# A change to a kernel

A Trainium2 kernel in Tile for eight cores. Each change is traced through the code before it is run; then its result is given, and at the end why.

## The inputs

From the reference program:

~~~python
D_MODEL = 1024
BATCH = 1
SEQ = 1024
DEPTH = 1
HEAD_DIM = 64
N_HEADS = D_MODEL // HEAD_DIM
N_HEADS_SB = N_HEADS // 2
N_HEADS_DIL = N_HEADS - N_HEADS_SB
D_SB = N_HEADS_SB * HEAD_DIM
D_DIL = N_HEADS_DIL * HEAD_DIM
D_IN = 3 * D_SB + 3 * D_DIL
D_FF = 2816
DILATED_PATTERNS = ((128, 1), (512, 4), (2048, 16))
BLOCK = 128
ROPE_THETA = 10000.0
RMS_EPS = 1e-6
HALF_STEP = 0.5
kernel_name = 'hybrid_stickbreak_dilated_macaron'
_drawn_inputs = setup_float32
def setup_float32(seed: int = 0) -> dict:
    key = jax.random.key(0)
    ks = jax.random.split(key, 16)
    def normal(k, shape, scale):
        return jax.random.normal(k, shape, jnp.float32) * scale
    def gain(k, shape):
        return 1.0 + 0.02 * jax.random.normal(k, shape, jnp.float32)
    dm, df = D_MODEL ** -0.5, D_FF ** -0.5
    return {
        'x': normal(ks[0], (BATCH, SEQ, D_MODEL), 1.0),
        'ffn1_norm': gain(ks[1], (DEPTH, D_MODEL)),
        'ffn1_w_gate': normal(ks[2], (DEPTH, D_MODEL, D_FF), dm),
        'ffn1_w_up': normal(ks[3], (DEPTH, D_MODEL, D_FF), dm),
        'ffn1_w_down': normal(ks[4], (DEPTH, D_FF, D_MODEL), df),
        'mix_norm': gain(ks[5], (DEPTH, D_MODEL)),
        'w_in': normal(ks[6], (DEPTH, D_MODEL, D_IN), dm),
        'sb_out_norm': gain(ks[7], (DEPTH, D_SB)),
        'dil_out_norm': gain(ks[8], (DEPTH, D_DIL)),
        'w_out': normal(ks[9], (DEPTH, D_MODEL, D_MODEL), dm),
        'ffn2_norm': gain(ks[10], (DEPTH, D_MODEL)),
        'ffn2_w_gate': normal(ks[11], (DEPTH, D_MODEL, D_FF), dm),
        'ffn2_w_up': normal(ks[12], (DEPTH, D_MODEL, D_FF), dm),
        'ffn2_w_down': normal(ks[13], (DEPTH, D_FF, D_MODEL), df),
        'final_norm': gain(ks[14], (D_MODEL,)),
    }
def setup_float32(seed=0):
    import zlib
    import numpy as np
    out = dict(_drawn_inputs(seed))
    spreads = {}
    factors = {'ffn1_norm': 5.052,
     'sb_out_norm': 5.703,
     'dil_out_norm': 5.956,
     'ffn2_norm': 8.0,
     'final_norm': 2.873}
    for name, (base, spread) in spreads.items():
        noise = np.random.default_rng([zlib.crc32(name.encode()), seed]).standard_normal(out[name].shape)
        drawn = base * np.exp(spread * noise) if base else spread * noise
        out[name] = jnp.asarray(drawn.astype(out[name].dtype))
    for name, factor in factors.items():
        out[name] = (out[name] * factor).astype(out[name].dtype)
    return out
def setup_inputs():
    return {k: jnp.asarray(v).astype(jnp.bfloat16) for k, v in setup_float32(0).items()}
~~~

## The kernel

This version passes the check below.

~~~python
import numpy as np
import ml_dtypes
import concourse.bass as bass
import concourse.tile as tile
from concourse import mybir
from concourse.libnrt import (
    PhysicalAddress,
    get_dma_mask_from_physical,
    logical_to_physical_core_id,
)
BF = mybir.dt.bfloat16
FP = mybir.dt.float16
F32 = mybir.dt.float32
I32 = mybir.dt.int32
ALU = mybir.AluOpType
ACT = mybir.ActivationFunctionType
AX = mybir.AxisListType
ENG = mybir.EngineType
GROUPS = [list(range(8))]
D, S, EPS = 1024, 1024, 1e-6
NK = 8
NM = 11
def input_shard_spec():
    return {
        "ffn1_w_gate": (None, None, "hbm"),
        "ffn1_w_up": (None, None, "hbm"),
        "ffn1_w_down": (None, "hbm", None),
        "ffn2_w_gate": (None, None, "hbm"),
        "ffn2_w_up": (None, None, "hbm"),
        "ffn2_w_down": (None, "hbm", None),
    }
def _tables():
    half = 32
    inv = 10000.0 ** (-np.arange(half, dtype=np.float64) / half)
    ang = np.arange(S, dtype=np.float64)[None, :] * inv[:, None]
    cos = np.concatenate([np.cos(ang)] * 2, 0)
    sin = np.concatenate([np.sin(ang)] * 2, 0)
    one = np.ones((64, S))
    cos = np.concatenate([one, cos], 0)
    sin = np.concatenate([0.0 * one, sin], 0)
    ql = np.arange(128)[:, None]
    u = np.arange(S)[None, :]
    d = 896 + ql - u
    c = ((d >= 0) & (d <= 128)).astype(int)
    c = c + ((d >= 0) & (d <= 512) & (d % 4 == 0)) + ((d >= 0) & (d % 16 == 0))
    lnc = np.where(c > 0, 8.0 * np.log(np.maximum(c, 1)), -1e30).astype(np.float32)
    kp = np.arange(128)[:, None]
    kk = np.arange(128)[None, :]
    fold = (kp % 64 == kk % 64).astype(np.float32) / 1024
    tri = -(kp >= kk).astype(np.float16)
    ones = -np.ones((128, 128), np.float16)
    big = (1024.0 * np.eye(128)).astype(np.float16)
    neg = np.where(kp >= kk, -60000.0, 0.0).astype(np.float16)
    perm = np.zeros((128, 128), np.float32)
    for a in range(32):
        perm[64 + a + 32, 64 + a] = -1.0
        perm[64 + a, 64 + a + 32] = 1.0
    blk = np.zeros((128, 128), np.float32)
    blk[:64, 0] = 1.0 / 512
    blk[64:, 1] = 1.0 / 512
    ident = np.eye(128, dtype=np.float32)
    h = np.concatenate([tri, ones, big, neg], 1)
    b = np.concatenate([ident, perm, blk], 1).astype(ml_dtypes.bfloat16)
    cs = np.concatenate([cos, sin], 1).astype(ml_dtypes.bfloat16)
    return h, b, cs, lnc, fold
def _route(arm, to_rank):
    rank = arm.logical % 8
    dst = logical_to_physical_core_id(arm.logical - rank + to_rank(rank), arm.node_id_4)
    mask = get_dma_mask_from_physical(int(arm) % 128, dst)
    return PhysicalAddress.from_phys(dst, node_id=arm.node_id_4), rank, mask
class Flag:
    def __init__(self):
        self.t = None
class Order:
    LAT = {"PE": 0.3, "ACT": 0.2, "DVE": 0.15, "POOL": 0.1}
    AGAIN = {"PE": 0.0, "ACT": 0.1, "DVE": 0.07, "POOL": 0.0}
    def __init__(self, slots):
        self.free = dict.fromkeys(self.LAT, 0.0)
        self.slots = {k: [0.0] * n for k, n in slots.items()}
        self.turn = dict.fromkeys(slots, 0)
        self.held = {k: [] for k in slots}
        self.tasks = []
        self.table = None
        self.now = 0.0
        self.cur = None
        self.mode = "F"
    @staticmethod
    def _mode(q):
        return q[3] if len(q) > 3 else "F"
    def spawn(self, gen, prio=5, at=None):
        t = {"g": gen, "r": self.now if at is None else at, "p": prio, "q": None, "end": 0.0}
        t["same"], t["eng"] = t["r"], None
        self.tasks.append(t)
        self._advance(t)
    def _advance(self, t):
        prev, self.cur = self.cur, t
        try:
            t["q"] = next(t["g"])
        except StopIteration:
            self.tasks.remove(t)
        self.cur = prev
    def set(self, flag, delay=0.0):
        flag.t = self.cur["r"] + delay
    def rel(self, tag):
        k = self.held[tag].pop(0)
        self.slots[tag][k] = self.cur["end"]
    def run(self):
        while self.tasks:
            moved = True
            while moved:
                moved = False
                for t in list(self.tasks):
                    if t not in self.tasks:
                        continue
                    q = t["q"]
                    if q[0] == "wait" and q[1].t is not None:
                        t["r"] = max(t["r"], q[1].t)
                        t["same"] = max(t["same"], q[1].t)
                        self._advance(t)
                        moved = True
            best = None
            for t in self.tasks:
                q = t["q"]
                if q[0] == "op":
                    st = max(t["same"] if q[1] == t["eng"] else t["r"], self.free[q[1]])
                    if q[1] == "ACT" and len(q) > 3 and q[3] != self.table:
                        st += 1.3
                elif q[0] == "acq":
                    k = self.turn[q[1]]
                    if self.slots[q[1]][k] is None:
                        continue
                    st = max(t["r"], self.slots[q[1]][k])
                else:
                    continue
                late = 0.12 * t["p"]
                if q[0] == "op" and q[1] == "PE" and self._mode(q) != self.mode:
                    late += 0.4
                key = (st + late, t["p"])
                if best is None or key < best[0]:
                    best = (key, st, t)
            assert best is not None, [t["q"] for t in self.tasks]
            _, st, t = best
            q = t["q"]
            if q[0] == "acq":
                k = self.turn[q[1]]
                self.slots_free = self.slots[q[1]][k]
                self.turn[q[1]] = (k + 1) % len(self.slots[q[1]])
                self.slots[q[1]][k] = None
                self.held[q[1]].append(k)
                t["r"] = max(t["r"], st)
                t["same"] = max(t["same"], self.slots_free)
            else:
                self.now = st
                e = st + q[2]
                self.free[q[1]] = e
                if q[1] == "PE":
                    if self._mode(q) != self.mode:
                        self.mode = self._mode(q)
                        self.free[q[1]] = e = e + 0.11
                elif len(q) > 3:
                    self.table = q[3]
                t["end"] = e
                t["r"] = e + self.LAT[q[1]]
                t["eng"], t["same"] = q[1], e + self.AGAIN[q[1]]
            self._advance(t)
def kernel(tc: tile.TileContext, ins: dict, outs: list) -> None:
    nc = tc.nc
    with (
        tc.sbuf_pool(name="const", bufs=1) as cp,
        tc.sbuf_pool(name="wts", bufs=1) as wp,
        tc.sbuf_pool(name="act", bufs=1) as ap,
        tc.psum_pool(name="ps", bufs=1) as ps,
    ):
        sh = {}
        for h in range(2):
            sh["rx1", h] = ap.tile([128, 512], BF, name=f"rx1_{h}")
            sh["rx3", h] = ap.tile([128, 512], BF, name=f"rx3_{h}")
            sh["xall", h] = ap.tile([128, 8, NK, 64], BF, name=f"xall_{h}")
            sh["oall", h] = ap.tile([128, 8, 64], BF, name=f"oall_{h}")
            sh["xa", h] = ap.tile([128, 2, NK, 64], BF, name=f"xa_{h}")
        with tc.collective(
            replica_groups=GROUPS, shared_outs=[t[:] for t in sh.values()], sems=12
        ) as cc:
            with tc.manual_schedule(
                engines={ENG.PE, ENG.Activation, ENG.DVE, ENG.Pool}
            ):
                _body(nc, tc, cc, ins, outs[0], cp, wp, ap, ps, sh)
def _body(nc, tc, cc, ins, out, cp, wp, ap, ps, sh):
    th, tb, tcs, tln, tfo = _tables()
    th_d = nc.inline_tensor(th, name="tab_h")
    tb_d = nc.inline_tensor(tb, name="tab_b")
    tcs_d = nc.inline_tensor(tcs, name="tab_cs")
    tln_d = nc.inline_tensor(tln, name="tab_ln")
    tfo_d = nc.inline_tensor(tfo, name="tab_fo")
    names = [(n, h) for n in ("rx1", "ag", "a2a", "x2", "rx3", "y") for h in range(2)]
    sem = dict(zip(names, cc.sems))
    pid = nc.sync.partition_id()
    oth = nc.s_assert_within(pid + 1 - (pid % 2) * 2, 0, 7)
    def hold(d, after):
        tc.add_manual_dep(
            d.ins, after.ins.name,
            mybir.DependencyInfo(mybir.DependencyClass.Sync, mybir.DependencyReason.DATA),
            reason="prefetch behind the exchange",
        )
    class Ffn:
        def __init__(self, pre):
            self.wg = wp.tile([128, NK, NM * 128], BF, name="wg", tag="wg")
            self.wu = wp.tile([128, NK, NM * 128], BF, name="wu", tag="wu")
            self.wd = wp.tile([128, NM, D], BF, name="wd", tag="wd")
            sg = ins[pre + "_w_gate"][0].rearrange("(k p) f -> p k f", p=128)
            su = ins[pre + "_w_up"][0].rearrange("(k p) f -> p k f", p=128)
            sd = ins[pre + "_w_down"][0].rearrange("(m p) d -> p m d", p=128)
            self.src = {"g": (self.wg, sg), "u": (self.wu, su), "d": (self.wd, sd)}
        def load(self, which, a, b, k0=0, k1=NK, eng=nc.sync):
            t, s = self.src[which]
            if which == "d":
                return eng.dma_start(out=t[:, a:b, :], in_=s[:, a:b, :])
            c = slice(a * 128, b * 128)
            return eng.dma_start(out=t[:, k0:k1, c], in_=s[:, k0:k1, c])
    xin = ins["x"][0]
    early = tc.sbuf_pool(name="early", bufs=1)
    pools = [early.__enter__()]
    xt = [pools[-1].tile([128, D], BF, name=f"xt{h}") for h in range(2)]
    def load_x(h):
        nc.sync.dma_start(out=xt[h][0:64, :], in_=xin[bass.ds(pid * 64 + h * 512, 64), :])
        nc.sync.dma_start(out=xt[h][64:128, :], in_=xin[bass.ds(oth * 64 + h * 512, 64), :])
    warm = cp.tile([128, 512], BF, name="warm")
    nc.vector.memset(warm[:], 0.0)
    dummy = cp.tile([128, 1], F32, name="dummy")
    nc.scalar.activation(dummy[:], warm[:, 0:1], ACT.Sqrt)
    f1 = Ffn("ffn1")
    load_x(0)
    tabb = cp.tile([128, 384], BF, name="tabb")
    nc.scalar.dma_start(out=tabb[:], in_=tb_d[:, :])
    ident, perm, blk = tabb[:, 0:128], tabb[:, 128:256], tabb[:, 256:258]
    graw1 = cp.tile([8, 128], BF, name="graw1")
    nc.scalar.dma_start(out=graw1[:], in_=ins["ffn1_norm"][0, :].rearrange("(k p) -> k p", p=128))
    f1.load("g", 0, 2, 0, 4, nc.scalar)
    load_x(1)
    f1.load("g", 0, 2, 4, 8)
    f1.load("u", 0, 2)
    f1.load("g", 2, 4)
    f1.load("u", 2, 4)
    graw = cp.tile([8, 128], BF, name="graw")
    for nm, c0 in (("sb_out_norm", 0), ("dil_out_norm", 64)):
        nc.sync.dma_start(
            out=graw[:, c0 : c0 + 64], in_=ins[nm][0, :].rearrange("(k p) -> k p", p=64)
        )
    for a, b in ((4, 6), (6, 8), (8, 11)):
        f1.load("g", a, b)
        f1.load("u", a, b)
    for a, b in ((0, 4), (4, 8), (8, 11)):
        f1.load("d", a, b)
    xp = []
    for h in range(2):
        t = ap.tile([128, 512], BF, name=f"xp{h}")
        for c in range(2):
            nc.sync.dma_start(
                out=t[64 * c : 64 * c + 64, :],
                in_=xin[bass.ds(pid * 64 + h * 512, 64), c * 512 : c * 512 + 512],
            )
        xp.append(t)
    wide = {}
    def wide_gain(nm, src):
        t = cp.tile([128, 512], BF, name="g_" + nm)
        for c in range(2):
            nc.sync.dma_start(
                out=t[64 * c : 64 * c + 64, :],
                in_=src[c * 512 : c * 512 + 512].unsqueeze(0).to_broadcast([64, 512]),
            )
        wide[nm] = t
    wide_gain("mix", ins["mix_norm"][0])
    fold = cp.tile([128, 128], F32, name="fold")
    nc.sync.dma_start(out=fold[:], in_=tfo_d[:, :])
    win = cp.tile([128, NK, 384], BF, name="win")
    win_src = ins["w_in"][0].rearrange("(k p) f -> p k f", p=128)
    for slot, grp in enumerate((0, 3, 1, 4, 2, 5)):
        nc.sync.dma_start(
            out=win[:, :, slot * 64 : slot * 64 + 64],
            in_=win_src[:, :, bass.ds(pid * 64 + grp * 512, 64)],
        )
    gain = cp.tile([128, 16], F32, name="gain")
    epst = cp.tile([128, 1], F32, name="epst")
    nc.gpsimd.memset(epst[:], EPS)
    nhalf = cp.tile([128, 1], F32, name="nhalf")
    nc.gpsimd.memset(nhalf[:], -0.5)
    qscale = cp.tile([128, 1], F32, name="qscale")
    nc.gpsimd.memset(qscale[0:64, :], 0.125)
    nc.gpsimd.memset(qscale[64:128, :], 1.0)
    first_half = (-7, 2)
    SLOTS = dict(g=2, u=2, c=2, o=1, e=1)
    od = Order(SLOTS | dict(w=4, p=2, pT=2))
    def pst(shape, dtype, name, tag):
        return ps.tile(shape, dtype, name=name, tag=tag, bufs=SLOTS[tag])
    def wt(shape, dtype, name, bufs=1):
        return ap.tile(shape, dtype, name=name, tag=name, bufs=bufs)
    def lt(shape, dtype, name, bufs=1):
        return pools[-1].tile(shape, dtype, name=name, tag=name, bufs=bufs)
    def flags(*names):
        return {(n, h): Flag() for n in names for h in range(2)}
    fl = flags(
        "xT", "hT", "hT2", "rx1", "own1", "xall", "q", "k", "v", "sps", "oall", "xa", "rx3", "own3"
    )
    def op(e, us, table=None):
        return ("op", e, us) if table is None else ("op", e, us, table)
    def wait(f):
        return ("wait", f)
    def acq(tag):
        return ("acq", tag)
    def act(cols):
        return 0.06 + cols * 0.00084
    def rstd(ss, n, name, tag=None):
        y = wt(list(ss.shape), F32, "y" + name)
        v = wt(list(ss.shape), F32, "v" + name)
        yield op("DVE", 0.07)
        nc.vector.tensor_scalar(v[:], ss, EPS, None, op0=ALU.add)
        yield op("POOL", 0.35 + 0.16 * ss.shape[1])
        nc.gpsimd.tensor_tensor(
            y[:], v[:], nhalf[:].to_broadcast(list(ss.shape)), op=ALU.pow
        )
        if tag:
            od.rel(tag)
        return y
    def rstd_act(ss, n, name, tag=None):
        y = wt(list(ss.shape), F32, "y" + name)
        yield op("ACT", 0.2, "sqrt")
        nc.scalar.activation(y[:], ss, ACT.Sqrt, scale=1.0 if tag else 1.0 / n, bias=epst[:])
        if tag:
            od.rel(tag)
        yield op("DVE", 0.07)
        nc.vector.reciprocal(y[:], y[:])
        return y
    def gate_up(f, rhs, hT, a, b, fast, tags, done, prio):
        c = b - a
        yield acq(tags[0])
        pg = pst([128, 4, 128], F32, "pg", tags[0])
        yield acq(tags[1])
        pu = pst([128, 4, 128], F32, "pu", tags[1])
        mid = Flag()
        for w, p in ((f.wg, pg), (f.wu, pu)):
            for m in range(c):
                yield op("PE", 0.53)
                for k in range(NK):
                    nc.tensor.matmul(
                        p[:, m, :], w[:, k, (a + m) * 128 : (a + m + 1) * 128], rhs(k),
                        start=(k == 0), stop=(k == NK - 1),
                    )
            if p is pg:
                od.set(mid)
        full = Flag()
        od.set(full)
        def evict():
            sg = wt([128, 4, 128], F32, "sg", bufs=2)
            yield wait(mid)
            if fast:
                yield op("ACT", act(c * 128), "silu")
                nc.scalar.activation(sg[:, :c, :], pg[:, :c, :], ACT.Silu)
                od.rel(tags[0])
                yield wait(full)
                yield op("DVE", 0.07 + c * 0.1)
                nc.vector.tensor_tensor(hT[:, a:b, :], sg[:, :c, :], pu[:, :c, :], op=ALU.mult)
                od.rel(tags[1])
            else:
                yield op("ACT", act(c * 128), "exp")
                nc.scalar.activation(sg[:, :c, :], pg[:, :c, :], ACT.Tanh, scale=0.5)
                yield op("DVE", 0.07 + c * 0.133)
                nc.vector.scalar_tensor_tensor(
                    sg[:, :c, :], sg[:, :c, :], 1.0, pg[:, :c, :], op0=ALU.add, op1=ALU.mult
                )
                od.rel(tags[0])
                yield wait(full)
                yield op("DVE", 0.07 + c * 0.133)
                nc.vector.tensor_tensor(hT[:, a:b, :], sg[:, :c, :], pu[:, :c, :], op=ALU.mult)
                od.rel(tags[1])
            if done is not None:
                od.set(done)
        od.spawn(evict(), prio, at=mid.t)
    last_down = [None]
    def down(f, hT, own):
        t0 = 0 if own else 64
        yield acq("c")
        po = pst([128, 512], F32, "pdn", "c")
        for m in range(NM):
            yield op("PE", 0.268, "C")
            for c in range(2):
                last_down[0] = nc.tensor.matmul(
                    po[64 * c : 64 * c + 64, :], hT[:, m, t0 : t0 + 64],
                    f.wd[:, m, c * 512 : c * 512 + 512], start=(m == 0), stop=(m == NM - 1),
                )
        return po
    def to_peer(dst, src, sm):
        inc = None
        for arm in tc.SwitchCoreId([ENG.Pool], n=128):
            pa, rank, mask = _route(arm, lambda r: r ^ 1)
            cc.remote_dma(
                dst, src, remote_sem=sm, pid=pa.pnc, routing_id=pa.rid, dma_engine_mask=mask
            )
            inc = mask.bit_count()
        cc.wait_inc(sm, inc, acquire=[dst])
    def send_partner(po, rx, sm, factor, flag):
        tx = wt([128, 512], BF, "tx")
        yield op("ACT", act(512))
        nc.scalar.activation(tx[:], po[:], ACT.Copy, scale=factor)
        od.rel("c")
        yield op("POOL", 1.0)
        to_peer(rx[:], tx[:], sm)
        od.set(flag, 1.0)
    def norm_of(x, name, by_act=False):
        ss = wt([128, 1], F32, "ss" + name)
        junk = wt([128, 512], BF, "junk")
        yield op("ACT", act(512) + 0.1)
        nc.scalar.activation(junk[:], x[:], ACT.Square, accum_out=ss[:])
        yield acq("e")
        pf = pst([128, 1], F32, "pf", "e")
        yield op("PE", 0.15)
        nc.tensor.matmul(pf[:], fold[:], ss[:], start=True, stop=True)
        return (yield from (rstd_act if by_act else rstd)(pf[:], D, name, "e"))
    def transposed(x, r, dst, g):
        xn = []
        for b in range(2):
            cols = slice(256 * b, 256 * b + 256)
            xn.append(wt([128, 256], BF, f"xn{b}"))
            yield op("DVE", 0.33)
            nc.vector.scalar_tensor_tensor(
                xn[b][:], x[:, cols], r[:], g[:, cols], op0=ALU.mult, op1=ALU.mult
            )
        yield acq("e")
        pt = pst([128, 4, 128], BF, "ptx", "e")
        for b in range(2):
            yield op("PE", 0.13)
            for c in range(2):
                nc.tensor.transpose(
                    pt[:, 2 * b + c, :], xn[b][:, c * 128 : c * 128 + 128], ident
                )
        to = dst.rearrange("p (H c) t -> p c H t", H=2)
        src = pt[:].rearrange("p c (H t) -> p c H t", H=2)
        other = Flag()
        def second():
            yield op("DVE", 0.2)
            nc.vector.tensor_copy(to[:, 2:4], src[:, 2:4])
            od.set(other)
        od.spawn(second(), -8, at=od.cur["r"])
        yield op("ACT", act(256))
        nc.scalar.copy(to[:, 0:2], src[:, 0:2])
        yield wait(other)
        od.rel("e")
    pwm = pst([128, 512], F32, "pwm", "o")
    for i in range(22):
        nc.tensor.matmul(pwm[:], warm[:, 0:128], warm[:], start=True, stop=True)
    def gains_in(src, c0, n):
        yield acq("e")
        gp = pst([128, 32], BF, "gp", "e")
        yield op("PE", 0.1)
        nc.tensor.transpose(gp[:, :n], src[:], ident[:n, :n])
        yield op("DVE", 0.1)
        nc.vector.tensor_copy(gain[:, c0 : c0 + n], gp[:, :n])
        od.rel("e")
    xT = [lt([128, NK, 128], BF, f"xT{h}") for h in range(2)]
    def first_norm(h):
        ss = wt([128, 2], F32, f"ss0{h}")
        s1 = wt([128, 1], F32, f"s10{h}")
        junk = wt([128, 512], BF, "junk")
        junkv = lt([128, 512], BF, "junkv", bufs=2)
        sq = Flag()
        def on_act():
            yield op("ACT", act(512) + 0.1)
            nc.scalar.activation(junk[:], xt[h][:, 0:512], ACT.Square, accum_out=ss[:, 0:1])
            od.set(sq)
        od.spawn(on_act(), h)
        yield op("DVE", 0.6)
        nc.vector.scalar_tensor_tensor(
            junkv[:], xt[h][:, 512:], 1.0, xt[h][:, 512:], op0=ALU.mult, op1=ALU.mult,
            accum_out=ss[:, 1:2],
        )
        yield wait(sq)
        yield op("DVE", 0.07)
        nc.vector.tensor_tensor(s1[:], ss[:, 0:1], ss[:, 1:2], op=ALU.add)
        r = yield from rstd_act(s1[:], D, f"a{h}")
        xn = lt([128, D], BF, "xn0", bufs=2)
        def half(c, done):
            cols = slice(512 * c, 512 * c + 512)
            yield op("DVE", 0.27)
            nc.vector.tensor_scalar(xn[:, cols], xt[h][:, cols], r[:], None, op0=ALU.mult)
            yield acq("c")
            pt = pst([128, 4, 128], BF, "pt0", "c")
            yield op("PE", 0.27)
            for k in range(4):
                nc.tensor.transpose(
                    pt[:, k, :], xn[:, (4 * c + k) * 128 : (4 * c + k + 1) * 128], ident
                )
            if c == 0:
                yield op("DVE", 0.6)
                nc.vector.tensor_tensor(
                    xT[h][:, 0:4, :], pt[:],
                    gain[:, 0:4].unsqueeze(2).to_broadcast([128, 4, 128]), op=ALU.mult,
                )
            else:
                yield op("ACT", 1.0)
                for k in range(4):
                    nc.scalar.activation(
                        xT[h][:, 4 + k, :], pt[:, k, :], ACT.Copy, scale=gain[:, 4 + k : 5 + k]
                    )
            od.rel("c")
            od.set(done)
        od.spawn(half(1, fl["xT", h]), h, at=od.cur["r"])
        yield from half(0, Flag())
    hT = [wt([128, NM, 128], BF, f"hT{h}") for h in range(2)]
    xr = [wt([128, 512], F32, f"xr_{h}") for h in range(2)]
    xnT = [wt([128, NK, 64], BF, f"xnT{h}") for h in range(2)]
    def finish_residual(h, po, src, rx, fac):
        base = wt([128, 512], F32, "base")
        yield op("DVE", 0.6)
        nc.vector.tensor_tensor(base[:], src[:], rx[:], op=ALU.add)
        yield op("DVE", 0.6)
        nc.vector.scalar_tensor_tensor(
            xr[h][:], po[:], fac, base[:], op0=ALU.mult, op1=ALU.add
        )
        od.rel("c")
    def first_chain(h, po):
        yield wait(fl["rx1", h])
        yield from finish_residual(h, po, xp[h], sh["rx1", h], 0.5)
        r = yield from norm_of(xr[h], f"m{h}")
        yield from transposed(xr[h], r, xnT[h][:], wide["mix"])
        yield op("POOL", 4.0)
        cc.remote_dma_broadcast_einops(
            sh["xall", h][:], xnT[h][:], remote_sem=sem["ag", h], repeat="R p k t -> S p R k t"
        )
        cc.wait_inc(sem["ag", h], 16, acquire=[sh["xall", h][:]])
        od.set(fl["xall", h], 1.0)
    late = {}
    def late_tables():
        tabh = cp.tile([128, 512], FP, name="tabh")
        ds = [nc.sync.dma_start(out=tabh[:], in_=th_d[:, :])]
        cs = cp.tile([128, 2 * S], BF, name="cs")
        ds.append(nc.sync.dma_start(out=cs[:], in_=tcs_d[:, :]))
        lnc = cp.tile([128, S], F32, name="lnc")
        ds.append(nc.sync.dma_start(out=lnc[:], in_=tln_d[:, :]))
        for d in ds:
            hold(d, last_down[0])
        late.update(tabh=tabh, cs=cs, lnc=lnc)
    def ffn1():
        def G(h, a, b, done=None):
            yield from gate_up(
                f1, lambda k: xT[h][:, k, :], hT[h], a, b, True, "gu", done, 4
            )
        def D(h):
            po = yield from down(f1, hT[h], False)
            od.spawn(send_partner(po, sh["rx1", h], sem["rx1", h], 0.5, fl["rx1", h]), -10,
                     at=od.cur["r"])
            po = yield from down(f1, hT[h], True)
            od.set(fl["own1", h])
            od.spawn(first_chain(h, po), -10, at=od.cur["r"])
        yield wait(fl["xT", 0])
        yield from G(0, 0, 2)
        yield wait(fl["xT", 1])
        yield from G(1, 0, 2)
        yield from G(0, 2, 4)
        yield from G(1, 2, 4)
        yield from G(0, 4, 8)
        yield from G(1, 4, 8)
        yield from G(0, 8, 11, fl["hT", 0])
        yield wait(fl["hT", 0])
        yield from D(0)
        late_tables()
        yield from G(1, 8, 11, fl["hT", 1])
        yield wait(fl["hT", 1])
        yield from D(1)
    f2 = None
    qT, kT, v, raw = [], [], [], {}
    mixer = tc.sbuf_pool(name="mixer", bufs=1)
    def open_mixer():
        early.__exit__(None, None, None)
        pools.append(mixer.__enter__())
        qT.extend(lt([128, 512], BF, f"qT{h}") for h in range(2))
        kT.append(lt([128, S], BF, "kT"))
        v.append(lt([128, 8, 128], BF, "v"))
    todo = []
    def prefetch_start():
        nonlocal f2
        f2 = Ffn("ffn2")
        wout = cp.tile([128, NK, D], BF, name="wout")
        wo = ins["w_out"][0].rearrange("(h r p) d -> r h p d", h=2, p=64)
        late["wout"] = wout
        cuts = ((0, 2), (2, 4), (4, 6), (6, 8), (8, 11))
        todo.extend((q,) for q in range(8))
        todo.extend((w, a, b, k, k + 4) for a, b in cuts for w in "gu" for k in (0, 4))
        todo.extend(("d", a, a + 1) for a in range(NM))
        late["wo"] = wo
    def prefetch(n, after):
        after = [after] * 3
        for _ in range(min(n, len(todo))):
            piece = todo.pop(0)
            if len(piece) > 1:
                d = f2.load(*piece)
            else:
                d = nc.sync.dma_start(
                    out=late["wout"][:, piece[0], :], in_=late["wo"][piece[0]]
                )
            hold(d, after[0])
            after = after[1:] + [d]
    def load_fgain():
        wide_gain("final", ins["final_norm"])
    scaled = Flag()
    def scale_wout():
        for q in range(8):
            w = late["wout"][:, q, :]
            if q % 2:
                yield op("DVE", 0.36)
                nc.vector.tensor_scalar(w, w, gain[:, 8 + q : 9 + q], None, op0=ALU.mult)
            else:
                yield op("ACT", act(1024))
                nc.scalar.activation(w, w, ACT.Copy, scale=gain[:, 8 + q : 9 + q])
        od.set(scaled)
    def rope(h, which, p):
        r_ = lt([128, 512], BF, "raw", bufs=2)
        yield op("ACT", act(512))
        nc.scalar.activation(
            r_[:], p[:], ACT.Copy, scale=qscale[:] if which == 0 else 1.0
        )
        od.rel("c")
        dst = qT[h][:] if which == 0 else kT[0][:, h * 512 : h * 512 + 512]
        yield acq("c")
        p = pst([128, 512], F32, "prp", "c")
        yield op("PE", 0.27)
        nc.tensor.matmul(p[:], perm, r_[:], start=True, stop=True)
        t1 = lt([128, 512], BF, "t1")
        t2 = lt([128, 512], BF, "t2")
        cs = late["cs"]
        yield op("DVE", 0.34)
        nc.vector.tensor_tensor(t1[:], r_[:], cs[:, h * 512 : h * 512 + 512], op=ALU.mult)
        yield op("DVE", 0.6)
        nc.vector.tensor_tensor(
            t2[:], p[:], cs[:, S + h * 512 : S + h * 512 + 512], op=ALU.mult
        )
        od.rel("c")
        yield op("DVE", 0.34)
        nc.vector.tensor_tensor(dst, t1[:], t2[:], op=ALU.add)
        od.set(fl["qk"[which], h])
    def v_rows(h, p):
        vT = lt([128, 512], BF, "vT", bufs=2)
        yield op("ACT", act(512))
        nc.scalar.activation(vT[:], p[:], ACT.Copy)
        od.rel("c")
        yield acq("e")
        pt = pst([128, 4, 128], BF, "pvt", "e")
        yield op("PE", 0.27)
        for t in range(4):
            nc.tensor.transpose(pt[:, t, :], vT[:, t * 128 : t * 128 + 128], ident)
        yield op("DVE", 0.34)
        nc.vector.tensor_copy(v[0][:, 4 * h : 4 * h + 4, :], pt[:])
        od.rel("e")
        od.set(fl["v", h])
    def qkv(h):
        yield wait(fl["xall", h])
        yield wait(fl["own1", 1])
        for which in range(3):
            yield acq("c")
            if h == 0 and which == 0:
                open_mixer()
            p = pst([128, 512], F32, "pqk", "c")
            first = None
            for k in range(NK):
                yield op("PE", 0.263)
                mm = nc.tensor.matmul(
                    p[:], win[:, k, 128 * which : 128 * which + 128], sh["xall", h][:, :, k, :],
                    start=(k == 0), stop=(k == NK - 1),
                )
                first = first or mm
            if which == 0:
                if h == 0:
                    prefetch_start()
                    prefetch(8, first)
                    wide_gain("ffn2", ins["ffn2_norm"][0])
                    prefetch(2, first)
                    od.spawn(scale_wout(), 0, at=od.cur["r"] + 5)
                else:
                    prefetch(len(todo), first)
                    load_fgain()
            od.spawn(rope(h, which, p) if which < 2 else v_rows(h, p), first_half[h], at=od.cur["r"])
    def sb_z(h, i):
        o = max(0, 128 * i - 512 * h)
        pz = pst([128, 512], F32, "pz", "u")
        nc.tensor.matmul(
            pz[:, o:], kT[0][0:64, 128 * i : 128 * i + 128], qT[h][0:64, o:],
            start=True, stop=True,
        )
        return pz, o
    def sb_mask(h, i, pz, o):
        if i >= 4 * h:
            nc.tensor.matmul(
                pz[:, o : o + 128], late["tabh"][:, 256:384], late["tabh"][:, 384:512],
                start=False, stop=False, skip_group_check=True,
            )
    sp, run, zms, pTs, ws = {}, {}, {}, {}, {}
    fr = {(h, i): Flag() for h in range(2) for i in range(8)}
    fs = {(h, i): Flag() for h in range(2) for i in range(8)}
    fw = {(h, i): Flag() for h in range(2) for i in range(8)}
    used = {i: Flag() for i in range(4)}
    read = {j: Flag() for j in range(4)}
    fz = [Flag() for _ in range(8)]
    fp = [Flag() for _ in range(8)]
    def softplus(h, i, pz, o):
        t = lt([128, 512], FP, f"sp{i}")
        sp[h, i] = t
        yield op("ACT", act(512 - o), "sp")
        nc.scalar.activation(t[:, o:], pz[:, o:], ACT.Softplus)
        od.rel("u")
        od.set(fs[h, i])
        if i == 0:
            od.set(fl["sps", h])
    def runs(h):
        last = 4 * h + 3
        od.set(fr[h, last])
        for i in range(last - 1, -1, -1):
            yield wait(fs[h, i + 1])
            on = max(0, 128 * (i + 1) - 512 * h)
            if i == last - 1:
                run[h, i] = (sp[h, last], on)
                od.set(fr[h, i])
                continue
            if h == 1 and i < 4:
                yield wait(used[i])
            rt = lt([128, 512], FP, f"run{i}")
            prev, po_ = run[h, i + 1]
            yield op("DVE", 0.07 + (512 - po_) * 0.00052)
            nc.vector.tensor_tensor(
                rt[:, po_:], sp[h, i + 1][:, po_:], prev[:, po_:], op=ALU.add
            )
            if on < po_:
                yield op("DVE", 0.1)
                nc.vector.tensor_copy(rt[:, on:po_], sp[h, i + 1][:, on:po_])
            run[h, i] = (rt, on)
            od.set(fr[h, i])
    def dl_max(h, j, piece, pd, c0, c1):
        if piece == 0:
            zms[j] = (
                lt([128, 128 * (j % 4 + 5)], F32, f"zm{j % 4}"),
                lt([128, 2], F32, f"m{j % 4}"),
                lt([128, 1], F32, f"mm{j % 4}"),
            )
        zm, m, mm = zms[j]
        l0 = (7 - j) * 128
        yield op("DVE", 0.07 + (c1 - c0) * 0.00104)
        nc.vector.tensor_tensor_reduce(
            zm[:, c0:c1], pd[:, : c1 - c0], late["lnc"][:, l0 + c0 : l0 + c1],
            1.0, -3.0e38, ALU.add, ALU.max, m[:, piece : piece + 1],
        )
        od.rel("g")
        if c1 == 128 * (j + 1):
            if piece == 1:
                yield op("DVE", 0.07)
                nc.vector.tensor_tensor(m[:, 0:1], m[:, 0:1], m[:, 1:2], op=ALU.max)
            yield op("DVE", 0.07)
            nc.vector.tensor_scalar(mm[:], m[:, 0:1], -0.125, None, op0=ALU.mult)
            od.set(fz[j])
    def scores(h):
        yield wait(fl["q", h])
        yield wait(fl["k", h])
        od.spawn(runs(h), first_half[h] - 1, at=od.cur["r"])
        last = 4 * h + 3
        for s in range(last + 1):
            i = last - s
            j, piece = (s, 0) if h == 0 else (4 + s // 2, s % 2)
            if h == 1 and i < 4:
                yield wait(used[i])
            if h == 1 and piece == 0:
                yield wait(read[j - 4])
            yield acq("u")
            yield acq("g")
            c0, c1 = 512 * piece, min(128 * (j + 1), 512 * piece + 512)
            w = 512 - max(0, 128 * i - 512 * h)
            yield op("PE", max(w, c1 - c0) * 0.00052, "R")
            pz, o = sb_z(h, i)
            pd = pst([128, 512], F32, "pd", "g")
            q0 = 128 * j - 512 * h
            nc.tensor.matmul(
                pd[:, : c1 - c0], qT[h][64:128, q0 : q0 + 128], kT[0][64:128, c0:c1],
                start=True, stop=True,
            )
            sb_mask(h, i, pz, o)
            od.spawn(softplus(h, i, pz, o), first_half[h] - 1, at=od.cur["r"])
            od.spawn(dl_max(h, j, piece, pd, c0, c1), first_half[h] - 1, at=od.cur["r"])
        for j in range(4 * h, 4 * h + 4):
            od.spawn(dl_row(h, j), first_half[h])
        od.spawn(sb_rows(h), first_half[h])
        od.spawn(values(h), first_half[h])
    def dl_row(h, j):
        yield wait(fl["sps", h])
        yield wait(fz[j])
        yield acq("p")
        n = 128 * (j + 1)
        zm, _, mm = zms[j]
        p = lt([128, S], BF, "p", bufs=2)
        den = lt([128, 1], F32, "den", bufs=4)
        yield op("ACT", act(n) + 0.2, "exp")
        nc.scalar.activation(
            p[:, :n], zm[:, :n], ACT.Exp, bias=mm[:], scale=0.125, accum_out=den[:]
        )
        if h == 0:
            od.set(read[j])
        yield op("DVE", 0.07)
        nc.vector.reciprocal(den[:], den[:])
        yield op("DVE", 0.07 + n * 0.0003)
        nc.vector.tensor_scalar(p[:, :n], p[:, :n], den[:], None, op0=ALU.mult)
        yield acq("c")
        pt = pst([128, 8, 128], BF, "ptd", "c")
        yield op("PE", 0.066 * (j + 1) + 0.05)
        for i in range(j + 1):
            nc.tensor.transpose(pt[:, i, :], p[:, i * 128 : i * 128 + 128], ident)
        od.rel("p")
        yield acq("pT")
        pT = lt([128, 8, 128], BF, "pT", bufs=2)
        yield op("DVE", 0.07 + n * 0.00052)
        nc.vector.tensor_copy(pT[:, : j + 1, :], pt[:, : j + 1, :])
        od.rel("c")
        pTs[j] = pT
        od.set(fp[j])
    def sb_rows(h):
        yield wait(fl["sps", h])
        for i in range(4 * h + 4):
            yield wait(fr[h, i])
            yield acq("w")
            yield acq("u")
            o = max(0, 128 * i - 512 * h)
            yield op("PE", (512 - o) * 0.00155 + 0.11, "R")
            pz, o = sb_z(h, i)
            sb_mask(h, i, pz, o)
            nc.tensor.matmul(
                pz[:, o:], late["tabh"][:, 0:128], sp[h, i][:, o:], start=False, stop=False,
                skip_group_check=True,
            )
            if (h, i) in run:
                rt, on = run[h, i]
                nc.tensor.matmul(
                    pz[:, on:], late["tabh"][:, 128:256], rt[:, on:], start=False, stop=False,
                    skip_group_check=True,
                )
            if h == 0:
                od.set(used[i])
            od.spawn(sb_exp(h, i, pz, o), first_half[h] - 1, at=od.cur["r"])
            if i >= 3:
                yield wait(fw[h, i - 3])
    def sb_exp(h, i, pz, o):
        w = lt([128, 512], BF, "w", bufs=4)
        yield op("ACT", act(512 - o), "exp")
        nc.scalar.activation(w[:, o:], pz[:, o:], ACT.Exp)
        od.rel("u")
        ws[h, i] = (w, o)
        od.set(fw[h, i])
    def values(h):
        yield wait(fl["v", h])
        yield acq("o")
        po = pst([128, 512], F32, "po", "o")
        n = 1 + h
        for s in range(4):
            sb = range(n * s, n * s + n)
            j = 4 * h + s
            for i in sb:
                yield wait(fw[h, i])
            yield wait(fp[j])
            a, b = [], []
            for i in sb:
                w, o = ws[h, i]
                a.append((po[0:64, o:], v[0][:, i, 0:64], w[:, o:], i == 0, i == 0, i > 0))
            q0 = 128 * s
            for i in range(j + 1):
                b.append(
                    (po[64:128, q0 : q0 + 128], v[0][:, i, 64:128], pTs[j][:, i, :],
                     i == 0, i == j, False)
                )
            yield op("PE", max(0.27 * n, 0.066 * (j + 1)), "C")
            while a or b:
                for x, c in ((a, 1), (b, 4)):
                    for _ in range(c):
                        if x:
                            o_, l_, r_, s_, e_, c_ = x.pop(0)
                            nc.tensor.matmul(o_, l_, r_, start=s_, stop=e_, skip_group_check=c_)
            for _ in sb:
                od.rel("w")
            od.rel("pT")
        oT = lt([128, 512], BF, "oT")
        other = Flag()
        def second():
            yield op("DVE", 0.34)
            nc.vector.tensor_copy(oT[:, 256:], po[:, 256:])
            od.set(other)
        od.spawn(second(), 0, at=od.cur["r"])
        yield op("ACT", act(256))
        nc.scalar.activation(oT[:, 0:256], po[:, 0:256], ACT.Copy)
        yield wait(other)
        od.rel("o")
        yield op("POOL", 1.2)
        cc.remote_dma_broadcast_einops(
            sh["oall", h][:], oT[:].rearrange("p (s t) -> p s t", s=8),
            remote_sem=sem["a2a", h], rearrange="R p S t -> S p R t",
        )
        cc.wait_inc(sem["a2a", h], 16, acquire=[sh["oall", h][:]])
        od.set(fl["oall", h], 1.2)
    def out_proj(h):
        yield wait(fl["oall", h])
        oall, xa = sh["oall", h], sh["xa", h]
        sq = wt([128, 8, 64], BF, "sq")
        rs = {}
        ready = Flag()
        def scales():
            yield op("DVE", 0.34)
            nc.vector.tensor_tensor(sq[:], oall[:], oall[:], op=ALU.mult)
            yield acq("c")
            pss = pst([128, 2], F32, "pss", "c")
            yield op("PE", 0.3, "C")
            for q in range(8):
                for c in range(2):
                    nc.tensor.matmul(
                        pss[64 * c : 64 * c + 64, :], sq[:, q, :], blk, start=(q == 0),
                        stop=(q == 7),
                    )
            rs["y"] = yield from rstd(pss[:], 512, "o", "c")
            od.set(ready)
        od.spawn(scales(), -16, at=od.cur["r"])
        yield wait(scaled)
        yield acq("e")
        yield acq("o")
        pw = (pst([128, 512], F32, "pwe", "e"), pst([128, 512], F32, "pwo", "o"))
        for q in range(8):
            yield op("PE", 0.268, "Q")
            for b in range(2):
                rows = slice(64 * b, 64 * b + 64)
                for c in range(2):
                    nc.tensor.matmul(
                        pw[b][64 * c : 64 * c + 64, :], oall[rows, q, :],
                        late["wout"][rows, q, c * 512 : c * 512 + 512], start=(q == 0),
                        stop=(q == 7),
                    )
        yield wait(ready)
        for b in range(2):
            yield op("DVE", 0.6)
            nc.vector.scalar_tensor_tensor(
                xr[h][:], pw[b][:], rs["y"][:, b : b + 1], xr[h][:], op0=ALU.mult, op1=ALU.add
            )
            od.rel("eo"[b])
        r = yield from norm_of(xr[h], "f")
        yield from transposed(xr[h], r, xa[:, 0], wide["ffn2"])
        yield op("POOL", 1.0)
        to_peer(xa[:, 1], xa[:, 0], sem["x2", h])
        od.set(fl["xa", h], 1.0)
    yalls = [sh["xall", h][:].rearrange("p r k t -> p r (k t)") for h in range(2)]
    yo = [wt([128, 512], BF, f"yo{h}") for h in range(2)]
    def to_first(h):
        yall = yalls[h]
        sm = sem["y", h]
        for arm in tc.SwitchCoreId([ENG.Pool], n=128):
            pa, rank, mask = _route(arm, lambda r: 0)
            cc.remote_dma(
                yall[:, rank, :], yo[h][:], remote_sem=sm, pid=pa.pnc, routing_id=pa.rid,
                dma_engine_mask=mask,
            )
            if rank == 0:
                base = arm.logical
                total = sum(
                    get_dma_mask_from_physical(
                        logical_to_physical_core_id(base + q, arm.node_id_4), int(arm) % 128
                    ).bit_count()
                    for q in range(8)
                )
                cc.wait_inc(sm, total, acquire=[yall[:, :, :]])
    def final(h, po):
        yield wait(fl["rx3", h])
        yield from finish_residual(h, po, xr[h], sh["rx3", h], 0.25)
        r = yield from norm_of(xr[h], "y", h == 1)
        yield op("DVE", 0.6)
        nc.vector.scalar_tensor_tensor(
            yo[h][:], xr[h][:], r[:], wide["final"][:], op0=ALU.mult, op1=ALU.mult
        )
        yield op("POOL", 1.2)
        to_first(h)
        for c in range(2):
            if h == 1 and c == 1:
                yield op("ACT", 0.1)
            (nc.sync, nc.scalar if h == 1 else nc.sync)[c].dma_start(
                out=out[0, h * 512 : h * 512 + 512, c * 512 : c * 512 + 512].rearrange(
                    "(r t) f -> t r f", t=64
                ),
                in_=yalls[h][64 * c : 64 * c + 64, :, :],
            )
    def ffn2():
        tags = {0: "gg", 1: "gu"}
        for h in range(2):
            yield wait(fl["xa", h])
            for a, b in ((0, 4), (4, 8), (8, 11)):
                yield from gate_up(
                    f2, lambda k: sh["xa", h][:, :, k, :], hT[h], a, b, False, tags[h],
                    fl["hT2", h] if b == NM else None, 4,
                )
            if h == 1:
                yield op("ACT", 0.05, "sqrt")
                nc.scalar.activation(dummy[:], epst[:], ACT.Sqrt)
            yield wait(fl["hT2", h])
            po = yield from down(f2, hT[h], False)
            od.spawn(send_partner(po, sh["rx3", h], sem["rx3", h], 0.25, fl["rx3", h]), 0,
                     at=od.cur["r"])
            po = yield from down(f2, hT[h], True)
            od.spawn(final(h, po), 0, at=od.cur["r"])
    od.table = "sqrt"
    od.free.update(PE=7.0, ACT=4.0, DVE=2.0)
    od.spawn(gains_in(graw1, 0, 8), 0, at=4.0)
    od.spawn(gains_in(graw, 8, 8), 0, at=22.0)
    od.spawn(first_norm(0), 0, at=5.1)
    od.spawn(first_norm(1), 1, at=6.3)
    od.spawn(ffn1(), 4)
    for h in range(2):
        od.spawn(qkv(h), first_half[h] + 1)
        od.spawn(scores(h), first_half[h])
        od.spawn(out_proj(h), -9)
    od.spawn(ffn2(), 6)
    od.run()
    mixer.__exit__(None, None, None)
~~~

## The check

Each version is built for the chip and then run in the instruction-level simulator with its race detector on. The run must end, and the outputs must be finite and agree with the reference within bounds. A version can fail by a data race, a semaphore race, a deadlock, NaN or inf, wrong values, a read of memory that it has not written, or a refusal by the build. The simulator fills memory that was never written with NaN and refuses most reads of bytes that still belong to an earlier tile. Tile gives a tile its slot at its first write; tiles of one tag take their slots in the order in which the code first writes them, while other ready work may be reordered; a deadlock over slots is found when the kernel is built. The race detector takes semaphore waits and drains, with what follows from them, as order. Queue order serves between TensorE's matmuls and transposes, except in the row-tile case below; on another engine it does not order a compute instruction's write after an earlier compute instruction's read, whatever the distance. It also counts as data races, when nothing orders them, two engines on one PSUM bank and 32-partition quadrant, reads included; two matmuls from different row tiles of one tiling mode into one bank and quadrant; and two Pool instructions in which different Q7 cores both read or both write the same 16 partitions, the cores being counted from each operand's start partition. A wait on an engine's compute instruction covers its earlier compute instructions. Most reads of SBUF or PSUM bytes last written under another tensor's name are refused, padding included.

## Change 1, to the kernel above

~~~diff
--- before.py
+++ after.py
@@ -73,6 +73,7 @@
         self.t = None
 class Order:
     LAT = {"PE": 0.3, "ACT": 0.2, "DVE": 0.15, "POOL": 0.1}
+    WINDOW = 0.3
     AGAIN = {"PE": 0.0, "ACT": 0.1, "DVE": 0.07, "POOL": 0.0}
     def __init__(self, slots):
         self.free = dict.fromkeys(self.LAT, 0.0)
@@ -118,13 +119,16 @@
                         t["same"] = max(t["same"], q[1].t)
                         self._advance(t)
                         moved = True
-            best = None
+            ready = []
             for t in self.tasks:
                 q = t["q"]
+                rank = t["p"]
                 if q[0] == "op":
                     st = max(t["same"] if q[1] == t["eng"] else t["r"], self.free[q[1]])
                     if q[1] == "ACT" and len(q) > 3 and q[3] != self.table:
                         st += 1.3
+                    if q[1] == "PE" and self._mode(q) != self.mode:
+                        rank += 3
                 elif q[0] == "acq":
                     k = self.turn[q[1]]
                     if self.slots[q[1]][k] is None:
@@ -132,14 +136,13 @@
                     st = max(t["r"], self.slots[q[1]][k])
                 else:
                     continue
-                late = 0.12 * t["p"]
-                if q[0] == "op" and q[1] == "PE" and self._mode(q) != self.mode:
-                    late += 0.4
-                key = (st + late, t["p"])
-                if best is None or key < best[0]:
-                    best = (key, st, t)
-            assert best is not None, [t["q"] for t in self.tasks]
-            _, st, t = best
+                ready.append((st, rank, t, q[1]))
+            assert ready, [t["q"] for t in self.tasks]
+            first = min(ready, key=lambda c: c[0])
+            st, _, t, _ = min(
+                (c for c in ready if c[3] == first[3] and c[0] <= first[0] + self.WINDOW),
+                key=lambda c: (c[1], c[0]),
+            )
             q = t["q"]
             if q[0] == "acq":
                 k = self.turn[q[1]]
@@ -600,6 +603,9 @@
             after = after[1:] + [d]
     def load_fgain():
         wide_gain("final", ins["final_norm"])
+    def preload():
+        yield op("ACT", 0.1, "sp")
+        nc.scalar.activation(dummy[:], epst[:], ACT.Softplus)
     scaled = Flag()
     def scale_wout():
         for q in range(8):
@@ -668,6 +674,7 @@
                 first = first or mm
             if which == 0:
                 if h == 0:
+                    od.spawn(preload(), 9, at=od.cur["r"])
                     prefetch_start()
                     prefetch(8, first)
                     wide_gain("ffn2", ins["ffn2_norm"][0])
~~~

### Trace

1. Hunks in order.
 - `WINDOW = 0.3`: a class constant; touches no buffer.
 - `run()`: the single `best` by `st + 0.12 * p` becomes a list `ready`. The earliest start fixes the resource (engine or tag), then the lowest rank starting within 0.3 on it is taken. A PE mode change adds 3 to the rank. This alters the emission order on PE, ACT, DVE and Pool and the acquisition order of tags g, u, c, o, e, w, p, pT.
 - `preload()`: one Softplus on ACT, `epst` [128,1] to `dummy` [128,1].
 - `qkv`: spawns `preload` at priority 9 when `h == 0 and which == 0`.
 No shape, semaphore or pool size changes.

2. Is the loop well formed? Tuples are `(st, rank, t, q[1])`; `first` and the second `min` use numeric keys, so dictionaries are never compared. Tags ("c", "g") cannot equal engine names ("PE"). `first` itself always meets the filter, so the generator is never empty. `q = t["q"]` follows as before.

3. Can an instruction be emitted before its producer? Within a task, order is the generator's; across tasks it goes through `Flag`s and `acq`. `gain` has no flag, so it needs numbers.
 - `gains_in(graw1)`: e at 4.0; PE at 7.0 (`PE=7.0`), end 7.1; DVE ready at 7.4.
 - `first_norm(0)`: DVE 5.1 to 5.7, ACT 4.0 to 4.59, sum at 5.77, sqrt 5.99 to 6.19, reciprocal 6.39. `first_norm(1)` could start DVE at 6.3 with rank 1; the window reaches 6.6, so rank 0 takes the reciprocal first. `half(0)` runs 6.53 to 6.80, `half(1)` to 7.07.
 - PE: gains at 7.0 beats the transposes, also at 7.0 (equal rank and start, list order). The transposes run 7.1 to 7.37, so the multiply reading `gain` is ready at 7.67.
 - DVE is next free at 7.07 and takes `first_norm(1)` to 7.67, the window to 7.37 not holding the gain copy at 7.40; at 7.67 the copy and the multiply have equal rank and start, and list order takes the copy. The copy is emitted first. The ACT readers of `gain[:, 4:8]` start near 7.94. Columns 8 to 15 are written near 22, well before `scale_wout`.

4. `dl_max` has an unflagged pair: piece 1 reads `m[:, 0:1]` from piece 0. For j=4 the pieces are columns 0..512 and 512..640. Both tasks have rank 1 (`first_half[1] - 1`). Piece 0 is ready earlier and stands earlier in `tasks`; on equal start `min` returns the first. Piece 0 is therefore emitted first.

5. Could a reordered acquisition stop `run()` at `assert ready`?
 - `dl_row` takes p, c, pT while `values` consumes j in order. Rows 0 to 3 share rank -7 and become ready at `fl["sps", 0]`, ties going to list order, so j=0,1 hold the two p slots; j=2 enters after `od.rel("p")`. Later rows cannot take both pT slots first.
 - Half 1 rows wait for `sps` of half 1, whose last scores wait for `read[3]`, so row 3 is past its exponential.
 - `out_proj(0)` may hold e while waiting for o held by `values(1)`; that task takes o only after `yield wait(fl["v", h])`, so it no longer needs e through `v_rows(1)`.
 - `sb_rows` holds w and wants u; `scores` holds u and wants g; g is freed by `dl_max`, which needs neither. No ring.

6. Are PSUM tiles overcommitted? `acq` still refuses a slot that is `None`, and each `rel` follows the emission of the last reader. So live tiles of a tag never exceed `SLOTS`, whatever rank chooses.

7. SBUF tags without `acq` matter more, since a second tile written before the first's last reader is emitted on the same engine would block it.
 - `sg` (2 buffers): the third gate-up needs a u slot (or both g slots), freed after the multiply that reads the first `sg`. Closed by `od.rel(tags[1])`.
 - `sp{i}`, `run{i}`: half 1 waits `used[i]`, set after `sb_rows(0, i)`; that walk begins only after `fr[0, 0]`, when every run of half 0 exists.
 - `zm`, `m`, `mm`: guarded by `read[j - 4]`.
 - `t1`, `t2` (1 buffer): q's and k's rope share rank -7, with only time between them.

8. `t1` with numbers, from the end of the own `down` of half 1 as 0 and with the PE mode change left out: q matmuls take 0.3 to 2.4, the ACT copy 2.7 to 3.19. At this release the rope's `acq("c")` now beats a waiting `qkv` within the window (rank -7 against -6), which hastens q. The prp matmul is 3.39 to 3.66. `first_chain(1)` at rank -10 puts its two `xn` steps on DVE at about 3.78 to 4.51, so q's `t1` is 4.51, `t2` 4.92 to 5.52, a rank -8 copy may slip in to 5.72, and the add follows. k's matmuls end near 5.0, its copy near 5.8, its `t1` near 6.6. The add precedes it by close to 0.8 µs. Should both wait on a busy DVE, equal starts give q by list order. The exposed case is k's `t1` ready as q's `t2` ends, which these times do not reach.

9. `xn0`, `xn1`, `sq`, `yo`, `ssf`: the two halves could meet in `out_proj` when `values(1)` delays half 0. `yo` of half 1 on Pool would then wait for half 0's DVE reads, which wait only on PE and the earlier Pool result; no cycle. For `xn0`, half 0's transposes acquire e as soon as it is freed, before half 1's DVE write starts 0.1 later; PE has no `ffn2` work yet, since `fl["xa", 0]` is unset.

10. `open_mixer` closes `early`. It follows `wait(fl["own1", 1])`, set after both `D` calls, hence after all readers of `xT`, `xt` and `xn0` are emitted. `late_tables` and f1's weight uses also precede it.

11. `preload`: `epst` was written by `nc.gpsimd.memset(epst[:], EPS)`; `dummy` is in `cp`, which stays open, and is read by nobody. ACT operands are legal fp32 SBUF. The Trainium skill says a load is put before every activation that needs another table set, so its late place costs time only.

12. Rank across PE modes: accumulations split over yields (`down`, `qkv`, `values`, `out_proj`) each own their bank, so other work between them does not clear their bits. The row-tile pair in `out_proj` writes separate banks, e and o; `scores` uses u and g.

13. Pool order decides the order of the cross-core sends. All cores run one emitted program, and each `wait_inc` follows its own send, so reordering keeps sends ahead of matching waits.

14. Forecast: no certain fault. The riskiest new orders are `t1`/`t2` in the two ropes, closed by the 0.8 µs spacing and list-order ties, and the unflagged `gain`, closed by the arithmetic of step 3. The leftover risk is a slot deadlock at build time. A pass is expected.

Verdict before the run: it passes the check (chance of passing: 72 in 100).

### Result

The version deadlocked.

~~~text
concourse.bass_interp.DeadlockException: Deadlock detected!
Tile t1_1162 (needed by I-1168, InstTensorTensor from kernel.py::636) is waiting for a slot of tag 't1' (without tag= or offset=, a tile's tag is its name) of pool 'mixer' (bufs=1); all of that tag's slots are held by t1_1139.
If the tiles on a line above must be live at the same time, raise bufs= for their tag or give some of them another tag.
Core 0, ins I-1170, InstTensorTensor from kernel.py::643 deadlocked waiting for instruction I-1168, InstTensorTensor from kernel.py::636 to start in instruction I-1170
Core 0, ins I-1172, InstTensorTensor from kernel.py::638 deadlocked waiting for instruction I-1170, InstTensorTensor from kernel.py::643 to start in instruction I-1172
Core 0, ins I-1177, InstTensorTensor from kernel.py::643 deadlocked waiting for instruction I-1168, InstTensorTensor from kernel.py::636 to complete in instruction I-1177
Core 0, ins I-1177, InstTensorTensor from kernel.py::643 deadlocked waiting for instruction I-1172, InstTensorTensor from kernel.py::638 to complete in instruction I-1177
Core 0, ins I-1182, InstMatmult from kernel.py::690 deadlocked waiting for instruction I-1177, InstTensorTensor from kernel.py::643 to complete in instruction I-1182
Core 0, ins I-1182, InstMatmult from kernel.py::690 deadlocked waiting for instruction I-1170, InstTensorTensor from kernel.py::643 to complete in instruction I-1182
Core 0, ins I-1184, InstMatmult from kernel.py::783 deadlocked waiting for instruction I-1177, InstTensorTensor from kernel.py::643 to complete in instruction I-1184
Core 0, ins I-1184, InstMatmult from kernel.py::783 deadlocked waiting for instruction I-1170, InstTensorTensor from kernel.py::643 to complete in instruction I-1184
Core 0, ins I-1184, InstMatmult from kernel.py::783 deadlocked waiting for instruction I-1182, InstMatmult from kernel.py::690 to start in instruction I-1184
Core 0, ins I-1185, InstMatmult from kernel.py::69
~~~

## Trying a fix

The message says that `t1_1162`, needed by I-1168 (line 636, the `t1` multiply in `rope`), waits for the one slot that `t1_1139` holds. I-1170 (line 643) is the other rope's add, the last reader of `t1_1139`, and it stands behind I-1168 on DVE. That closes the ring; the lines after it are followers, and the last is cut. Step 7 named this pair, and steps 7 and 8 rested it on time. The new choice in `run()` moved the times. Both ropes of a half share a rank, and the add becomes ready 0.07 after `t2` ends (`AGAIN`), so a second `t1` ready by that end starts sooner and wins. The repair has to emit the add before the next `t1` whatever the times. A model slot `t`, held from `t1` to the add, does so for `t1` and `t2`. Raising `bufs` would cost 2048 bytes per partition in a nearly full SBUF.

~~~diff
--- before.py
+++ after.py
@@ -293,5 +293,5 @@
     first_half = (-7, 2)
     SLOTS = dict(g=2, u=2, c=2, o=1, e=1)
-    od = Order(SLOTS | dict(w=4, p=2, pT=2))
+    od = Order(SLOTS | dict(w=4, p=2, pT=2, t=1))
     def pst(shape, dtype, name, tag):
         return ps.tile(shape, dtype, name=name, tag=tag, bufs=SLOTS[tag])
@@ -630,4 +630,5 @@
         yield op("PE", 0.27)
         nc.tensor.matmul(p[:], perm, r_[:], start=True, stop=True)
+        yield acq("t")
         t1 = lt([128, 512], BF, "t1")
         t2 = lt([128, 512], BF, "t2")
@@ -642,4 +643,5 @@
         yield op("DVE", 0.34)
         nc.vector.tensor_tensor(dst, t1[:], t2[:], op=ALU.add)
+        od.rel("t")
         od.set(fl["qk"[which], h])
     def v_rows(h, p):
~~~

`od.rel("t")` runs only after the add is emitted, so no later rope can write `t1` or `t2` ahead of it. The holder of `t` already holds its `c` tile and then needs only DVE, so the waiting rope, which holds the other `c` tile, closes no ring. No space is added. What remains is that later emission times shift, and another single-buffer tag such as `base` or `sq`, spaced by time alone, may show. Chance of passing: 77 in 100.

The patched version passed the check.

The pass confirms that holding `t` from `t1` to the add closes the ring. It does not show by what times the order arose, and the patched version was not run on a chip. The patch cures the fault. It gives up no overlap, as the single buffers require that order, and it keeps the window. `raw` and `base` still have no acquire. "Nearly full SBUF" was tested by no run.

## Why change 1 failed

The rule is the tool's: a slot is given at first write, in the order in which the code writes a tag's tiles. Under the old keys v's `qkv` likely took the c slot freed when k's copy ends, at s (s − 0.72 against s + 0.2 − 0.84). k's `prp` then had to wait for q's `t2`. The window picks rank −7 over −6 instead.

On a chip. The build stops while the instructions are being ordered, so no program exists and nothing reaches a chip.

The trace in hindsight. Step 8 went wrong. It named the exact exposure, "k's `t1` ready as q's `t2` ends", then dismissed it with one hand-built timeline whose 0.8 µs rested on assumed starts. It also misplaced the contest for c: "the rope's `acq("c")` now beats a waiting `qkv`", which "hastens q". On its own times k's `qkv` asks for c at 2.7 and q's rope only at 3.39, so k already has its slot. The contest that matters is k's rope against v's `qkv`, and the window hastens k.

Following the two c slots in turn would have shown this. Under the old keys v wins by 0.08, and k's `prp` must follow the `od.rel("c")` after q's `t2`. Its 0.27 plus the PE latency of 0.3 then puts k's `t1` at least 0.57 after `t2`, against 0.07 for the add. The window removes that protection.

Step 7 was right that the two ropes have "only time between them". Step 14 repeats step 8's error when it counts the pair as closed by spacing and "list-order ties": list order settles only equal starts, and a start 0.07 earlier is no tie. The patched version needs neither argument, since `t` is released only after the add is emitted.

To carry over. When a change alters the rule by which a kernel's own scheduler orders its emission, list every tag, with one buffer or more, that has more tiles than buffers and no acquire of its own, and find which slot wait or flag keeps a later tile's first write behind the last use of the tile whose slot it takes. If only modelled times separate them, count the tag as exposed.
